# A change to a kernel

A Trainium2 kernel in raw Bass. Each change is traced through the code before it is run; then its result is given, and at the end why.

## The inputs

From the reference program:

~~~python
D_MODEL = 2048
BATCH = 1
SEQ = 256
DEPTH = 1
D_MIX = D_MODEL
SSD_WIDTH = D_MIX // 2
ATT_WIDTH = D_MIX - SSD_WIDTH
SSD_HEAD_DIM = 64
SSD_HEADS = SSD_WIDTH // SSD_HEAD_DIM
SSD_GROUPS = 2
SSD_STATE = 128
SSD_CHUNK = 128
CONV_WIDTH = 4
CONV_CH = SSD_WIDTH + 2 * SSD_GROUPS * SSD_STATE
ATT_HEAD_DIM = 64
ATT_HEADS = ATT_WIDTH // ATT_HEAD_DIM
ATT_KV_HEADS = 4
ATT_GROUP = ATT_HEADS // ATT_KV_HEADS
KV_WIDTH = ATT_KV_HEADS * ATT_HEAD_DIM
CMP_BLOCK = 32
CMP_STRIDE = 16
CMP_HIDDEN = 256
SEL_BLOCK = 64
N_SELECT = 16
WINDOW = 512
Q_BLOCK = 128
N_BRANCH = 3
ROPE_THETA = 500000.0
ROPE_DIM = ATT_HEAD_DIM // 4
D_FF = -((-8 * D_MODEL) // (3 * 256)) * 256
NORM_EPS = 1e-6
NEG_INF = -1e30
FORCE_SCORE = 1e4
IN_WIDTHS = (SSD_WIDTH, CONV_CH, SSD_HEADS, ATT_WIDTH, KV_WIDTH, KV_WIDTH, KV_WIDTH, KV_WIDTH, KV_WIDTH, KV_WIDTH, ATT_HEADS * N_BRANCH)
D_IN = sum(IN_WIDTHS)
D_MIX_2 = D_MODEL
D_FOX = D_MIX_2 // 2
D_HGRN = D_MIX_2 - D_FOX
FOX_HEADS = 8
def setup_inputs(seed=0):
    out = dict(first_inputs(seed))
    for name, value in second_inputs(seed + 1).items():
        if name != "x":
            out[name + "_2"] = value
    return out
def setup_inputs(seed=0):
    import zlib
    import numpy as np
    out = dict(_drawn_inputs(seed))
    spreads = {}
    factors = {'conv_b': 2.723,
     'cmp_pe_k': 8.0,
     'g_mix_pre_2': 2.698,
     'g_hgrn_out_2': 34.892,
     'g_mix_post_2': 32.732,
     'g_ffn_pre_2': 41.439,
     'conv_b_2': 40.329,
     'g_ffn_post_2': 187.303,
     'g_ple_in_2': 189.705,
     'g_ple_post_2': 200.0}
    for name, (base, spread) in spreads.items():
        noise = np.random.default_rng([zlib.crc32(name.encode()), seed]).standard_normal(out[name].shape)
        drawn = base * np.exp(spread * noise) if base else spread * noise
        out[name] = jnp.asarray(drawn.astype(out[name].dtype))
    for name, factor in factors.items():
        out[name] = (out[name] * factor).astype(out[name].dtype)
    return out
~~~

## The kernel

This version passes the check below. Parts that the changes do not touch are left out, as marked.

~~~python
from contextlib import ExitStack
import numpy as np
import concourse.bass as bass
from concourse import mybir
F32 = mybir.dt.float32
F32R = mybir.dt.float32r
U8 = mybir.dt.uint8
ALU = mybir.AluOpType
ACT = mybir.ActivationFunctionType
AX = mybir.AxisListType
ds = bass.ds
P = 128
TOK = 256
NT = TOK // P
D = 2048
KT = D // P
# ... lines 17 to 26 left out
CMP_BLOCK, CMP_STRIDE, CMP_HID = 32, 16, 256
NCMP = (TOK - CMP_BLOCK) // CMP_STRIDE + 1
# ... lines 29 to 51 left out
C_COS = C_CMP + NT * NCMP
# ... lines 53 to 60 left out
def constants():
# ... lines 62 to 70 left out
    for t in range(NT):
        pos = t * P + i
        end = np.arange(NCMP) * CMP_STRIDE + CMP_BLOCK - 1
        c[:, C_CMP + t * NCMP:C_CMP + (t + 1) * NCMP] = end[None, :] <= pos[:, None]
# ... lines 75 to 101 left out
def plan():
    full = lambda w, n: [(w, c * CW, CW) for c in range(n)]
    pairs = lambda a, b, off: [x for c in range(NFF) for x in ((a, c * CW, CW), (b, off + c * CW, CW))]
    table = [
        ("in1", [("w_in", c0, w) for c0, w in IN1], KT),
        ("out1", full("w_out", 4), KT),
        ("ffn1", pairs("w_gate", "w_up", 0), KT),
        ("down1", full("w_down", 4), FKT),
        ("in2", [("w_in_2", c0, w) for c0, w in IN2], KT),
        ("out2", full("w_out_2", 4), KT),
        ("ffn2", pairs("w_up_2", "w_up_2", FF), KT),
        ("down2", full("w_down_2", 4), FKT),
        ("proj", full("w_ple_proj_2", 4), PLE // P),
        ("ple", full("w_ple_gate_2", 4), KT),
# ... lines 116 to 124 left out
def two_blocks(nc, a, upto=99):
# ... lines 126 to 128 left out
    with ctx:
        def at(name, shape, dt, offset):
            size = int(np.prod(shape[1:])) * (1 if dt == U8 else 4)
            assert offset % 32 == 0 and offset + size <= nc.sbuf_usable_end, (name, offset + size)
            return nc.alloc_sbuf_tensor_at(name, shape, dt, offset=offset)
# ... lines 134 to 141 left out
        AH = at("AH", [P, KT, TOK], F32R, o_a)
        AL = at("AL", [P, KT, TOK], F32R, o_a + KT * TOK * 4)
# ... lines 144 to 147 left out
        o_c = o_a + 2 * KT * TOK * 4
        C = at("C", [P, C_N], F32, o_c)
# ... lines 150 to 160 left out
        SM = at("SM", [P, 16], F32, o_c)
        o_c += 64
        EPSC = at("EPSC", [P, 8], F32, o_c)
        o_c += 32
        PS = at("PS", [P, NT, 4], F32, o_c)
        o_c += 32
        GP = at("GP", [P, D], F32, o_c)
        o_gp = (o_c + 511) // 512 * 512
        o_b = o_gp + D * 4
        XN = at("XN", [P, NT, D], F32, o_b)
        OH2 = at("OH2", [P, KT, TOK], F32R, o_b + NT * D * 4)
        OL2 = at("OL2", [P, KT, TOK], F32R, o_b + NT * D * 4 + KT * TOK * 4)
        XT = at("XT", [P, NT, SSD_W], F32, o_gp)
        MF = at("MF", [P, len(LEVELS) * P], F32, o_gp)
        PCT = at("PCT", [P, 2, NT, 2, P], F32, o_gp)
        ZS = at("ZS", [P, NT, W_KS], F32, o_gp + 4096)
        QT = at("QT", [P, 8, TOK], F32, o_b)
        QU0 = at("QU0", [P, 4, TOK], F32, o_b + 4096)
        KTT = at("KTT", [P, 2, NKV, TOK], F32, o_b + 8192)
        M = at("M", [P, NT, SSD_H, P], F32, o_b)
        OHS = at("OHS", [P, 8, TOK], F32R, o_b)
        OLS = at("OLS", [P, 8, TOK], F32R, o_b + 8192)
        S = at("S", [P, 3, 2, 2, TOK], F32, o_b + 16384)
        PT = at("PT", [P, 2, 2, 4, P], F32, o_b + 28672)
        XD = at("XD", [P, NT, SSD_W], F32, o_b + 16384)
        XS = at("XS", [P, SSD_W], F32, o_b + 24576)
        STA = at("STA", [P, SSD_G, CW], F32, o_b + 28672)
        YOFF = at("YOFF", [P, SSD_W], F32, o_b + 32768)
        JUNK = at("JUNK", [P, NT, SSD_W], F32, o_b + 16384)
        OHA = at("OHA", [P, 8, TOK], F32R, o_b + 36864)
        OLA = at("OLA", [P, 8, TOK], F32R, o_b + 45056)
        W1K = at("W1K", [P, KT, CMP_HID], F32, o_b + 16384)
        W1V = at("W1V", [P, KT, CMP_HID], F32, o_b + 32768)
        KVD = at("KVD", [P, 2, NT, NKV, 2, HD], F32, o_b + 49152)
        KSD = at("KSD", [P, NT, NKV, 2, HD], F32, o_b + 49152)
        BD = at("BD", [P, NKV, 4, HD], F32, o_b + 53248)
        KFK = at("KFK", [P, KT, 60], F32, o_b + 57344)
        KFV = at("KFV", [P, KT, 60], F32, o_b + 61184)
# ... lines 199 to 205 stand in the diff
        HK = at("HK", [P, 2, 60], F32, o_x + 10368)
        W2K = at("W2K", [P, 2, 2, HD], F32, o_x + 4096)
        W2V = at("W2V", [P, 2, HD], F32, o_x + 5120)
        RK = at("RK", [P, 4, NKV, ROPE_HALF], F32, o_x + 5632)
        KCB = at("KCB", [P, NKV, 32], F32, o_x + 10880)
        CBM = at("CBM", [P, NT * SSD_G, P], F32, o_x + 9216)
        YS = at("YS", [P, NT, SSD_W], F32, o_x)
        BT = at("BT", [P, SSD_G, P], F32, o_x + 8192)
        o_z = o_x + 12416
        ZZ = at("ZZ", [P, NT, SSD_W], F32, o_z)
        VR = at("VR", [P, 6, P], F32, o_z)
        ZW = at("ZW", [P, NT, 2 * W_KW], F32, o_z)
        ZC = at("ZC", [P, NT, W_KC], F32, o_z + 3072)
        PC = at("PC", [P, NT, 8, 32], F32, o_z + 4480)
        AT = at("AT", [P, 224], F32, o_z + 6528)
        CX = at("CX", [P, 64], F32, o_z + 7424)
        CM = at("CM", [P, NT, NCMP], F32, o_z + 7680)
        o_q = o_z + 8192
        ZQ0 = at("ZQ0", [P, NT, W_Q], F32, o_q)
        ZQ1 = at("ZQ1", [P, NT, W_Q], F32, o_q + 4096)
        QU1 = at("QU1", [P, 4, TOK], F32, o_q)
        AL_ = at("AL_", [P, 2, 8, P], F32, o_q)
        SD = at("SD", [P, 16, 16], F32, o_q + 8192)
        in1_homes = [ZC[:], ZQ0[:], ZS[:], ZW[:, :, 0:W_KW], ZW[:, :, W_KW:2 * W_KW], ZQ1[:]]
        in1_homes += [ZX[:, :, i * W_XB:(i + 1) * W_XB] for i in (3, 2, 1, 0)] + [ZZ[:, :, 0:CW], ZZ[:, :, CW:2 * CW]]
        def in1_home(c):
            return in1_homes[c]
        GATES = ZW[:, :, O_GATE - O_KW:O_GATE - O_KW + 3 * NH]
        DTS = ZX[:, :, CONV1:CONV1 + SSD_H]
        NM, SUM = AT[:, 96:160], AT[:, 160:224]
        FH = at("FH", [P, FKT, TOK], F32R, o_b)
        FL = at("FL", [P, FKT, TOK], F32R, o_b + FKT * TOK * 4)
        SG = at("SG", [P, NT, CW], F32, o_gp)
        HT = at("HT", [P, NT, CW], F32, o_gp + 4096)
        UT = at("UT", [P, NT, CW], F32, o_gp)
        GC = at("GC", [P, 4, TOK], F32, o_gp + 4096)
        UC = at("UC", [P, 4, TOK], F32, o_b + 2 * FKT * TOK * 4)
        Z2 = at("Z2", [P, NT, D_IN2], F32, o_b)
# ... lines 244 to 267 left out
        GS = at("GS", [P, NT, CW], F32, o_b + NT * D * 4 + 2 * KT * TOK * 4)
        pg = ctx.enter_context(nc.psum_tensor("pg", [P, 4, CW], F32))
        pt = ctx.enter_context(nc.psum_tensor("pt", [P, 4, CW], F32))
# ... lines 271 to 279 left out
        bc_landed, p_landed, cmpw_landed, gain_landed = sem("bc_landed"), sem("p_landed"), sem("cmpw_landed"), sem("gain_landed")
# ... lines 281 to 289 left out
        kc_turned, kflat, hid_sum, hid_act = sem("kc_turned"), sem("kflat"), sem("hid_sum"), sem("hid_act")
# ... lines 291 to 305 left out
        q_turned, q_out, cs_sum, cs_ready, cs_exp = sem("q_turned"), sem("q_out"), sem("cs_sum"), sem("cs_ready"), sem("cs_exp")
# ... lines 307 to 339 left out
        def bc(ap, *shape):
            return ap.to_broadcast([P, *shape])
# ... lines 342 to 413 left out
        def _(pool):
# ... lines 415 to 434 left out
            def load_w1(w, dst, i, step):
                pool.wait_ge(step_used, step)
                rows = slice(i * (D // 4), (i + 1) * (D // 4))
                load(dst[:, 4 * i:4 * i + 4, :], a[w][0, rows].rearrange("(k p) n -> p k n", p=P), cmpw_landed)
            def twice(dst, z, c0):
                for t in range(NT):
                    for h in range(NKV):
                        src = z[:, t, c0 + h * HD:c0 + (h + 1) * HD].unsqueeze(1).to_broadcast([P, 2, HD])
# ... lines 443 to 445 left out
            def rope(z):
                for t in range(NT):
                    x = z[:, t, 0:NKV * HD].rearrange("p (h d) -> p h d", d=HD)
                    x1, x2 = x[:, :, 0:ROPE_HALF], x[:, :, ROPE_HALF:2 * ROPE_HALF]
                    cs = bc(C[:, C_COS + t * ROPE_HALF:C_COS + (t + 1) * ROPE_HALF].unsqueeze(1), NKV, ROPE_HALF)
                    sn = bc(C[:, C_SIN + t * ROPE_HALF:C_SIN + (t + 1) * ROPE_HALF].unsqueeze(1), NKV, ROPE_HALF)
# ... lines 452 to 461 left out
            if upto >= 2:
# ... lines 463 to 467 left out
                for i in range(4):
                    load_w1("cmp_w1_k", W1K, i, 10 + 2 * i)
                for i in range(4):
                    load_w1("cmp_w1_v", W1V, i, 18 + i)
                pool.wait_ge(step_used, 22)
                for i in range(2):
                    load(W2K[:, :, i, :], a["cmp_w2_k"][0].rearrange("(k p) n -> p k n", p=P), cmpw_landed)
                load(W2V[:], a["cmp_w2_v"][0].rearrange("(k p) n -> p k n", p=P), cmpw_landed)
# ... lines 476 to 505 left out
        def _(act):
# ... lines 507 to 514 left out
            def split(n, d=0, w=None):
# ... lines 516 to 521 left out
                A(whi[:, n % RING, 0:w], raw[:, n % RING, 0:w], ACT.Copy).then_inc(hi_ready, 1)
# ... lines 523 to 542 left out
            def evac_copy(dst, g, scale=1.0):
                def f(c, dc, used):
# ... lines 545 to 551 left out
                    A(dst[:, 0, ds(dc * CW + g["chunks"][c][1], w)], pg[:, b, 0:w], ACT.Copy, scale=scale).then_inc(chunk_out[0], 1)
                return f
            def evac_in1(c):
# ... lines 555 to 559 left out
                A(in1_home(c)[:, 0], in1_bank(c, 0)[:, 0:w], ACT.Copy, scale=SM[:, 4:5]).then_inc(chunk_out[0], 1)
# ... lines 561 to 577 left out
            def norm(i, src, n, junk, dst):
                squares(i, src, junk)
                take_root(i, n)
                if dst is not None:
                    act.wait_ge(rstd_ready, i + 1)
                    A(dst, src, ACT.Copy, scale=SM[:, 4:5]).then_inc(xn0, 1)
            def root_table():
                A(EPSC[:, 2:3], EPSC[:, 0:1], ACT.Sqrt)
            def prep(p, cols, hi, c, kt0=0):
                for g in (2 * c, 2 * c + 1):
                    act.wait_ge(turned, quarters(p) + g + 1)
                    src = pt[:, g % 4, :].rearrange("p (k n) -> p k n", k=2)
                    for k in range(2):
# ... lines 591 to 593 left out
                        ins = A(hi[:, kt - kt0, :], src[:, k, :], ACT.Copy, scale=sc)
# ... lines 595 to 597 left out
            def silu(k0, k1):
                act.wait_ge(cv_sum, 12 - k0)
                A(XC[:, k0:k1, :], XC[:, k0:k1, :], ACT.Silu).then_inc(cv_act, 1)
# ... lines 601 to 606 left out
            def z_gate(i):
                chunks_read(act, Z_IN + i)
                z = ZZ[:, :, i * CW:(i + 1) * CW]
                A(z, z, ACT.Silu).then_inc(z_silu, 1)
            def x_back(i):
                act.wait_ge(xt_turned, i + 1)
                act.wait_ge(consts_set, 3)
                if i:
                    A(BT[:].rearrange("p g n -> p (g n)"), pt[:, 2, 0:2 * P], ACT.Copy)
                A(XT[:, :, (1 - i) * CW:(2 - i) * CW], pt[:, 0:2, :], ACT.Copy).then_inc(xt_out, 1)
            def dt_exps():
                act.wait_ge(dt_u, 1)
                A(SD[:, 2:4, :], SD[:, 2:4, :], ACT.Exp, scale=-1.0).then_inc(dt_exp, 1)
                A(SD[:, 14, :], BV[:, B_ALOG:B_ALOG + 16], ACT.Exp).then_inc(dt_exp, 1)
            def dt_log():
                act.wait_ge(dt_u, 2)
                A(SD[:, 6:8, :], SD[:, 4:6, :], ACT.Ln).then_inc(dt_ln, 1)
            def decays():
                act.wait_ge(acum_ready, 1)
                A(SD[:, 11:13, :], SD[:, 11:13, :], ACT.Exp).then_inc(decay_col, 1)
            def seg_lower(n, h0, h1):
                t, g = n // 2, n % 2
                if n == 0 and h0 == 0:
                    act.wait_ge(adt_ready, 1)
                    act.wait_ge(q_turned, 10)
                if n >= 2:
                    act.wait_ge(seg_sum, n - 1)
                for h in range(h0, h1):
                    k = 8 * g + h
                    ins = A(AL_[:, g, h, :], C[:, C_LOW:C_LOW + P], ACT.Copy, scale=SD[:, 2 + t, k:k + 1])
                if h1 == 8:
                    ins.then_inc(seg_low, 1)
            def seg_decay(n):
                t, g = n // 2, n % 2
                act.wait_ge(seg_sum, n + 1)
                A(M[:, t, 8 * g:8 * g + 8, :], pt[:, 0:2, :].rearrange("p b (h n) -> p (b h) n", n=P), ACT.Exp).then_inc(seg_exp, 1)
            def states():
                act.wait_ge(st_sum, 1)
# ... lines 645 to 651 stand in the diff
                A(HK[:], hid[:, 0:2, 0:60], ACT.Copy).then_inc(hid_act, 1)
                act.wait_ge(zeroed, 2)
                for m in range(2):
                    for h in range(NKV):
                        x = hid[:, 2 + m, h * NCMP:(h + 1) * NCMP].unsqueeze(1).to_broadcast([P, 4, NCMP])
                        ins = A(HV[:, m, h, :, 0:NCMP], x, ACT.Copy)
                ins.then_inc(hid_act, 1)
            def cmp_keys():
                act.wait_ge(cmp_sum, 1)
                for e in range(2):
                    pr = slice(64 * e, 64 * e + 64)
                    A(KCB[pr, :, 16 * e:16 * e + NCMP], pt[pr, 1, 256:316].rearrange("p (h i) -> p h i", h=NKV), ACT.Copy)\
                        .then_inc(cmp_kv, 1)
            def q_copy(n):
                act.wait_ge(q_turned, n + 1)
                if n < 2:
                    dst, src = (QU0[:], QT[:, 0:4, :])[n], pt[:, 2 - 2 * n:4 - 2 * n, :].rearrange("p b (c n) -> p (b c) n", n=TOK)
                else:
                    x = (n - 2) % 4
                    dst, src = (QU1[:, x, :] if n < 6 else QT[:, 4 + x, :]), misc[:, 0:TOK]
                A(dst, src, ACT.Copy).then_inc(q_out, 1)
            def k_copy(b):
                act.wait_ge(k_turned, b + 1)
                A(KTT[:, b], pt[:, 2:4, :].rearrange("p b (c n) -> p (b c) n", n=TOK), ACT.Copy).then_inc(k_out, 1)
            def gate():
                chunks_read(act, GATE_IN)
                act.wait_ge(kc_turned, 4)
                A(AT[:, 0:96].rearrange("p (t g) -> p t g", t=2), GATES, ACT.Sigmoid).then_inc(gates, 1)
            def cs_soft(i):
                act.wait_ge(cs_ready, i + 1)
                A(SC[:], SC[:], ACT.Exp).then_inc(cs_exp, 1)
            def pc_copy(n):
                act.wait_ge(pc_turned, n + 1)
                if n == 0:
                    act.wait_ge(consts_set, 3)
                    A(PCT[:, 0].rearrange("p t k n -> p (t k n)"), pt[:, 2, :], ACT.Copy).then_inc(pct_ready, 1)
                else:
                    A(PCT[:, 1, n - 1].rearrange("p k n -> p (k n)"), misc[:, 0:TOK], ACT.Copy).then_inc(pct_ready, 1)
            def s_soft(u):
                nk = P * (1 + UNITS[u][1])
                act.wait_ge(s_max, u + 1)
                for j in range(4):
                    x = S[:, u % 3, j // 2, j % 2, 0:nk]
                    ins = A(x, x, ACT.Exp, bias=NM[:, 4 * u + j:4 * u + j + 1], scale=HD ** -0.5,
                            accum_out=SUM[:, 4 * u + j:4 * u + j + 1])
                ins.then_inc(s_exp, 1)
            def p_copy(v, kb):
# ... lines 699 to 701 left out
                A(PT[:, v % 2, kb], bank4(2), ACT.Copy).then_inc(p_out, 1)
            def o_high(v):
                b, t, kv = UNITS[v]
                act.wait_ge(o_sum, v + 1)
                A(OHA[:, 2 * kv:2 * kv + 2, t * P:(t + 1) * P], pt[:, 3, 0:TOK].rearrange("p (x n) -> p x n", x=2), ACT.Copy).then_inc(o_hi, 1)
# ... lines 707 to 813 left out
            def f1_hi(c, d):
                act.wait_ge(f_turned, c + d)
                A(FH[:, ds((d + c - 1) * 4, 4), :], pt[:, 0:2, :].rearrange("p b (c n) -> p (b c) n", n=TOK), ACT.Copy)\
                    .then_inc(f_hi, 1)
            def f1_silu(c, d):
# ... lines 819 to 824 left out
                for t in range(NT):
                    A(SG[:, t, :], pg[:, b + t, :], ACT.Silu, scale=SM[:, 4 + t:5 + t]).then_inc(chunk_out[t], 1)
            def f2_up(c, d):
# ... lines 828 to 830 left out
                A(UT[:, 0, :], pg[:, b, :], ACT.Copy, scale=SM[:, 4:5]).then_inc(chunk_out[0], 1)
                act.wait_ge(c_sum, 2 * c - 1 + d * 2)
                A(GC[:], GC[:], ACT.Silu).then_inc(c_silu, 1)
# ... lines 834 to 841 left out
            def f2_gate(c, d):
# ... lines 843 to 848 left out
                A(UT[:, 0, :], pg[:, b, :], ACT.Copy, scale=SM[:, 4:5]).then_inc(chunk_out[0], 1)
            def f2_hi(c, d):
                act.wait_ge(c_prod, c + d)
                A(FH[:, ds((d + c - 1) * 4, 4), :], UC[:], ACT.Copy).then_inc(f_hi, 1)
# ... lines 853 to 859 left out
            def fox_q():
                act.wait_ge(fq_turned, 1)
                A(QF[:], pt[:].rearrange("p b (c n) -> p (b c) n", n=TOK), ACT.Copy).then_inc(fq_out, 1)
# ... lines 863 to 867 left out
            def fox_sums():
                act.wait_ge(fc_sum, 1)
                A(CB[:], pt[:].rearrange("p b (c n) -> p (b c) n", n=TOK), ACT.Copy, scale=-1.0).then_inc(fc_out, 1)
            def fox(u):
# ... lines 872 to 879 left out
                if 1 <= u < 9:
# ... lines 881 to 884 left out
                    A(PF[:, (u - 1) % 2, :, 0:t + 1, :],
                      bank4(2).rearrange("p (j k) n -> p j k n", j=2)[:, :, 0:t + 1, :], ACT.Copy).then_inc(fp_out, 1)
# ... lines 887 to 895 left out
            def hgrn_sums():
                act.wait_ge(hc_sum, 1)
                A(CUM[:].rearrange("p t n -> p (t n)"), pt[:].rearrange("p b n -> p (b n)"), ACT.Copy).then_inc(hc_out, 1)
            def hgrn_q():
                act.wait_ge(hq_turned, 1)
                A(HQ[:].rearrange("p t n -> p (t n)"), pt[:].rearrange("p b n -> p (b n)"), ACT.Copy).then_inc(hq_out, 1)
# ... lines 902 to 914 left out
            def lv_copy(l):
                act.wait_ge(lv_sum, l + 2)
                b = lv_bank(l)
                if l == 0:
                    A(HX[:], pt[:, 0:2, :].rearrange("p b (h n) -> p (b h) n", n=P), ACT.Copy).then_inc(lv_copied, 1)
# ... lines 920 to 924 left out
                for m in range(64 // w):
                    r = slice(2 * w * m, 2 * w * m + w)
                    ins = A(dst[r, :, 2 * w * m + w:2 * w * (m + 1)], src[r, :, w * m:w * (m + 1)], ACT.Copy)
# ... lines 928 to 935 left out
            def hg_gate(i):
                chunks_read(act, G["in2"]["C"] + HG0_IN + i)
                x = Z2[:, :, O2_HG + i * CW:O2_HG + (i + 1) * CW]
                A(x, x, ACT.Silu).then_inc(hg_silu, 1)
            pre0 = lambda c: lambda: prep(0, lambda k: V_ATTN + k, AH, c)
            act.wait_ge(consts_set, 2)
            A(EPSC[:, 3:4], EPSC[:, 0:1], ACT.Copy)
# ... lines 943 to 1008 left out
            def p_parts():
                act.wait_ge(p_tr, 1)
                A(PH[:], pt[:, 3, :].rearrange("p (k n) -> p k n", k=2), ACT.Copy).then_inc(p_hi, 1)
# ... lines 1012 to 1025 left out
            def e_copy(c):
                act.wait_ge(step_used, p0["N"] + c + 1)
                for t in range(NT):
                    A(E[:, t, c * CW:(c + 1) * CW], e_bank(c, t), ACT.Copy).then_inc(e_out, 1)
# ... lines 1030 to 1080 left out
        def _(dve):
# ... lines 1082 to 1210 left out
            def kv_flat(b):
                dst, pe_ = (KFK, V_PEK) if b < 2 else (KFV, V_PEV)
                h0 = 2 * (b % 2)
                dve.wait_ge(kc_turned, 4)
                for l in range(2):
                    pr = slice(64 * l, 64 * l + 64)
                    src = pt[pr, b, :].rearrange("p (h a t l) -> p l h t a", h=2, l=2, t=8)[:, l]
                    for th in range(2):
                        for h in range(2):
                            o = dst[pr, 8 * th:8 * th + 8, (h0 + h) * NCMP:(h0 + h + 1) * NCMP]
                            pe2 = VT[pr, pe_ + 8 * th:pe_ + 8 * th + 8].unsqueeze(2).to_broadcast([64, 8, NCMP])
                            ins = V.tensor_tensor(o, src[:, h, :, th:th + NCMP], pe2, ALU.add)
# ... lines 1223 to 1234 left out
            def dt_abs():
                dve.wait_ge(bc_landed, 80)
                chunks_read(dve, XB_IN)
                bias = bc(BV[:, B_DT:B_DT + 16].unsqueeze(1), 2, 16)
# ... lines 1239 to 1246 left out
            def dt_rest():
# ... lines 1248 to 1257 left out
                V.tensor_tensor(dt2(2), dt2(4), bc(SD[:, 14, :].unsqueeze(1), 2, 16), ALU.mult).then_inc(adt_ready, 1)
# ... lines 1259 to 1264 left out
            def c_by_b():
                dve.wait_ge(cb_sum, 1)
                V.tensor_tensor(CBM[:], bank4(3), bc(C[:, C_TRI:C_TRI + P].unsqueeze(1), 4, P), ALU.mult).then_inc(cb_masked, 1)
            def decayed(n):
# ... lines 1269 to 1272 left out
                V.tensor_tensor(m, m, bc(CBM[:, 2 * t + g, :].unsqueeze(1), 8, P), ALU.mult).then_inc(m_ready, 1)
            def x_by_dt(i):
# ... lines 1275 to 1277 left out
                V.tensor_tensor(x(XD), x(XT), bc(SD[:, 0:2, 8 * g:8 * g + 8].unsqueeze(3), 2, 8, HD), ALU.mult).then_inc(xd_ready, 1)
            hd = lambda z: z.rearrange("p (h d) -> p h d", d=HD)
            def x_decayed():
                dve.wait_ge(xd_ready, 2)
                dve.wait_ge(decay_col, 1)
                V.tensor_tensor(hd(XS[:]), hd(XD[:, 0, :]), bc(SD[:, 11, :].unsqueeze(2), 16, HD), ALU.mult).then_inc(xs_ready, 1)
            def y_skip(t):
                link(V.tensor_tensor(hd(YS[:, t, :]), hd(XT[:, t, :]), bc(BV[:, B_DSK:B_DSK + 16].unsqueeze(2), 16, HD), ALU.mult))
# ... lines 1286 to 1291 left out
            def y_off():
                dve.wait_ge(yo_sum, 1)
                link(V.tensor_tensor(hd(YOFF[:]), pt[:, 2:4, :].rearrange("p b (h d) -> p (b h) d", d=HD),
                                     bc(SD[:, 12, :].unsqueeze(2), 16, HD), ALU.mult))
# ... lines 1296 to 1298 left out
            def cmp_values():
                dve.wait_ge(cmp_sum, 1)
                for h in range(NKV):
                    V.tensor_tensor(BD[:, h, :, :], bc(pt[:, 2, h * HD:(h + 1) * HD].unsqueeze(1), 4, HD),
                                    bc(C[:, C_BLK:C_BLK + 4].unsqueeze(2), 4, HD), ALU.mult).then_inc(cmp_kv, 1)
            def cmp_masks():
# ... lines 1305 to 1307 left out
                link(V.tensor_scalar(CM[:].rearrange("p t n -> p (t n)"), C[:, C_CMP:C_CMP + NT * NCMP], 1.0, 1e30, ALU.subtract, ALU.mult))
            def rope(i):
# ... lines 1310 to 1312 left out
                turn = lambda o: bc(C[:, o:o + NT * ROPE_HALF].rearrange("p (t d) -> p t d", t=NT).unsqueeze(2), NT, 8, ROPE_HALF)
# ... lines 1314 to 1321 left out
            def cs_scores(i):
                dve.wait_ge(cs_sum, i + 1)
                src = (pt[:, 0, 0:TOK], misc[:, 0:TOK])[i].rearrange("p (t h i) -> p t h i", t=NT, i=16)[:, :, :, 0:NCMP]
                for t in range(NT):
                    ins = V.scalar_tensor_tensor(SC[:, t], src[:, t], HD ** -0.5, bc(CM[:, t].unsqueeze(1), 8, NCMP), ALU.mult, ALU.add)
# ... lines 1327 to 1329 left out
                V.tensor_tensor(flat, flat, bc(CX[:, 0:16].unsqueeze(2), 16, NCMP), ALU.subtract).then_inc(cs_ready, 1)
            def cs_probs(i):
# ... lines 1332 to 1337 left out
                link(V.tensor_tensor(flat, flat, bc(CX[:, 16:32].unsqueeze(2), 16, NCMP), ALU.mult))
                if i:
                    dve.wait_ge(pc_turned, 1)
                m = bc(C[:, C_CMP:C_CMP + NT * NCMP].rearrange("p (t n) -> p t n", t=NT).unsqueeze(2), NT, 8, NCMP)
                V.tensor_tensor(PC[:, :, :, 0:NCMP], SC[:], m, ALU.mult).then_inc(pc_ready, 1)
            def s_masks(u):
# ... lines 1344 to 1350 left out
                mask = C[:, C_ZC + (0 if t else P):C_ZC + 2 * P].unsqueeze(1).unsqueeze(1)
# ... lines 1352 to 1356 left out
            def s_scale(v):
# ... lines 1358 to 1367 left out
                V.tensor_tensor(x, x, bc(co.unsqueeze(2), 4, nk), ALU.mult).then_inc(s_scaled, 1)
# ... lines 1369 to 1522 left out
            def fox_abs():
                chunks_read(dve, G["in2"]["C"] + F_IN)
                v, e = SF_[:, 0:16], SF_[:, 16:32]
                b8 = bc(BV[:, B_BF:B_BF + 8].unsqueeze(1), 2, 8)
# ... lines 1527 to 1535 left out
            def fox(u):
                if u == 0:
                    dve.wait_ge(fc_out, 1)
                if u < 8:
# ... lines 1540 to 1548 left out
                    link(V.tensor_tensor(y, y, bc(C[:, C_ZC + P:C_ZC + 2 * P].unsqueeze(1), 2, P), ALU.add))
# ... lines 1550 to 1552 left out
                if u >= 2:
# ... lines 1554 to 1558 left out
                    V.tensor_tensor(YF[:, t, hp * 256:(hp + 1) * 256].rearrange("p (j n) -> p j n", j=2),
                                    pt[:, 3, 0:256].rearrange("p (j n) -> p j n", j=2),
                                    bc(SF_[:, 100:102].unsqueeze(2), 2, P), ALU.mult).then_inc(fo_out, 1)
# ... lines 1562 to 1574 left out
            def lv_differ(l):
                if l == 0:
# ... lines 1577 to 1579 left out
                    link(V.tensor_tensor(x0, c0[:, :, 63:64].to_broadcast([P, 16, 64]), c0, ALU.subtract))
                    x0, c0 = (y[:, 0].rearrange("p (h a n) -> p h a n", h=8, a=2) for y in (LG[0], CUM))
                    V.tensor_tensor(x0[:, :, 0, :], x0[:, :, 0, :], c0[:, :, 1, 63:64].to_broadcast([P, 8, 64]), ALU.add)
                    x1, c1 = (y[:, 1].rearrange("p (h a n) -> p h a n", h=8, a=2) for y in (LG[0], CUM))
                    V.tensor_tensor(x1[:, :, 1, :], c1[:, :, 1, :], c1[:, :, 0, 63:64].to_broadcast([P, 8, 64]), ALU.add).then_inc(lv_diff, 1)
# ... lines 1585 to 1587 left out
                ref = c[:, :, :, 0, b - 1:b].to_broadcast([P, NT, W2 // (2 * b), b])
# ... lines 1589 to 1607 left out
            def lv_diagonal():
# ... lines 1609 to 1611 left out
                mask = bc(MK[:, 7 * P:8 * P].unsqueeze(1), 8, P)
# ... lines 1613 to 1615 left out
            def lv_take(l):
# ... lines 1617 to 1624 left out
                V.copy_predicated(dst, bc(mask.unsqueeze(1), 16, n, b), src).then_inc(lv_taken, 1)
            def ho_gain():
                for t in range(NT):
                    dve.wait_ge(ho_out, t + 1)
                    V.tensor_tensor(heads(YO)[:, t], ho_banks(t), bc(BV[:, B_GO:B_GO + P].unsqueeze(1), 8, P), ALU.mult)\
# ... lines 1630 to 1633 left out
            def ho_norm():
# ... lines 1635 to 1637 left out
                r = HN[:, 0:16].rearrange("p (t h) -> p t h", t=2).unsqueeze(3).to_broadcast([P, NT, 8, P])
# ... lines 1639 to 1646 left out
            def vectors():
# ... lines 1648 to 1651 left out
                g = VT[:, V_GMIX:V_GMIX + KT]
                V.tensor_tensor(g, g, VT[:, V_FIN:V_FIN + KT], ALU.mult).then_inc(vec_ready, 1)
# ... lines 1654 to 1790 left out
        def _(pe):
            mm, tr = nc.tensor.matmul, nc.tensor.transpose
            no = lambda *_: None
            def step(n, d, b, kt0, w, first, last, hi=AH, lo=AL):
                pe.wait_ge(lo_ready, n + 1 + d)
                for k in range(SK):
                    wh = whi[:, n % RING, k * w:(k + 1) * w]
                    wl = wlo[:, n % RING, k * w:(k + 1) * w]
                    for t in range(NT):
# ... lines 1800 to 1802 left out
                        mm(o, xh, wh, start=first and k == 0, stop=False)
                        mm(o, xh, wl, start=False, stop=False)
                        ins = mm(o, xl, wh, start=False, stop=last and k == SK - 1)
# ... lines 1806 to 1822 left out
            def last_two(n, b, kt0, hi, lo):
                for t in range(NT):
                    o = pg[:, b + t, :]
                    for i in range(2):
                        if t == 0:
                            pe.wait_ge(lo_ready, n + i + 1)
                        for k in range(SK):
# ... lines 1830 to 1833 left out
                            mm(o, xh, wh, start=False, stop=False)
                            mm(o, xh, wl, start=False, stop=False)
                            ins = mm(o, xl, wh, start=False, stop=i == 1 and k == SK - 1)
# ... lines 1837 to 1840 left out
            def step_in1(n):
# ... lines 1842 to 1844 left out
                for t in range(NT):
# ... lines 1846 to 1848 left out
                    for k in range(SK):
# ... lines 1850 to 1853 left out
                        mm(o, xh, wh, start=j == 0 and k == 0, stop=False)
                        mm(o, xh, wl, start=False, stop=False)
                        ins = mm(o, xl, wh, start=False, stop=j == 7 and k == SK - 1)
                ins.then_inc(step_used, 1)
            def turn(p, src, c):
                for g in (2 * c, 2 * c + 1):
                    if g >= 4:
                        pe.wait_ge(a_lo, quarters(p) + g - 3)
                    for k in range(2):
                        for t in range(NT):
                            ins = tr(pt[:, g % 4, (2 * k + t) * P:(2 * k + t + 1) * P], src(2 * g + k, t), ident)
# ... lines 1865 to 1902 left out
            def kv_turn():
                pe.wait_ge(vec_ready, 3)
                pe.wait_ge(kv_twice, 1)
                for b in range(4):
                    for h in range(2):
                        for t in range(NT):
                            src = KVD[:, b // 2, t, 2 * (b % 2) + h].rearrange("p a d -> p (a d)")
                            ins = tr(pt[:, b, h * TOK + t * P:h * TOK + (t + 1) * P], src, ident)
                    ins.then_inc(kc_turned, 1)
            def q_half(z, b):
                for x in range(4):
                    for t in range(NT):
                        ins = tr(pt[:, b + x // 2, (x % 2) * TOK + t * P:(x % 2) * TOK + (t + 1) * P], z[:, t, x * P:(x + 1) * P], ident)
                ins.then_inc(q_turned, 1)
            def q_first():
                chunks_read(pe, Q0_IN)
                pe.wait_ge(kflat, 4)
                q_half(ZQ0, 2)
            def q_rotated():
                pe.wait_ge(roped, 1)
                q_half(ZQ0, 0)
            def q_tile(n):
                x = n % 4
                if n == 0:
                    chunks_read(pe, Q1_IN)
                if n == 4:
                    pe.wait_ge(roped, 2)
                    pe.wait_ge(cs_read, 2)
                pe.wait_ge(q_out, 2 + n)
                for t in range(NT):
                    ins = tr(misc[:, t * P:(t + 1) * P], ZQ1[:, t, x * P:(x + 1) * P], ident)
                ins.then_inc(q_turned, 1)
            def k_turn(b):
                pe.wait_ge(k_twice, b + 1)
                if b == 0:
                    pe.wait_ge(q_out, 1)
                else:
                    pe.wait_ge(cmp_kv, 6)
                for kv in range(NKV):
                    for t in range(NT):
# ... lines 1943 to 1961 stand in the diff
                pe.wait_ge(k_out, 1)
                for m in range(2):
                    mm(pt[:, 1, 256:316], W2K[:, m].rearrange("p a d -> p (a d)"), HK[:, m, :], start=m == 0, stop=m == 1)
                for h in range(NKV):
                    for m in range(2):
                        ins = mm(pt[:, 2, h * HD:(h + 1) * HD], HV[:, m, h].rearrange("p g i -> p (g i)"), W2V[:, m, :],
                                 start=m == 0, stop=m == 1)
                ins.then_inc(cmp_sum, 1)
            def cs(i):
                if i == 0:
                    pe.wait_ge(cmp_kv, 6)
                else:
                    pe.wait_ge(q_out, 6)
                dst, q = ((pt[:, 0, 0:TOK], QU0), (misc[:, 0:TOK], QU1))[i]
                for t in range(NT):
                    for x in range(4):
                        c0 = t * P + x * 32
                        ins = mm(dst[:, c0:c0 + 32], q[:, x, t * P:(t + 1) * P], KCB[:, 2 * i + x // 2, :], start=True, stop=True)
                ins.then_inc(cs_sum, 1)
            def pc_turn(i, ts, dst):
                pe.wait_ge(pc_ready, i + 1)
                if i:
                    pe.wait_ge(q_out, 10)
                    pe.wait_ge(pct_ready, 1 + ts[0])
                else:
                    pe.wait_ge(k_out, 2)
                for n, t in enumerate(ts):
                    for k in range(2):
                        c0 = (2 * n + k) * P
                        ins = tr(dst[:, c0:c0 + P], PC[:, t, 4 * k:4 * k + 4, :].rearrange("p h i -> p (h i)"), ident)
                ins.then_inc(pc_turned, 1)
            def scores(u):
                b, t, kv = UNITS[u]
                nk = P * (1 + t)
                if u == 0:
                    pe.wait_ge(cs_read, 1)
                    pe.wait_ge(q_out, 2)
                    pe.wait_ge(k_out, 1)
# ... lines 2000 to 2003 left out
                if kv >= 2:
                    pe.wait_ge(q_out, 4 + 2 * kv)
                for x in range(2):
                    for e in range(2):
                        pr = slice(64 * e, 64 * e + 64)
                        ins = mm(pt[:, e, x * nk:(x + 1) * nk], QT[pr, 2 * kv + x, t * P:(t + 1) * P], KTT[pr, b, kv, 0:nk],
                                 start=True, stop=True)
                ins.then_inc(s_sum, 1)
            def p_turn(v, kb):
# ... lines 2013 to 2018 left out
                for j in range(4):
                    ins = tr(pt[:, 2, j * P:(j + 1) * P], S[:, v % 3, j // 2, j % 2, kb * P:(kb + 1) * P], ident)
                ins.then_inc(p_turned, 1)
            def p_values(v):
# ... lines 2023 to 2028 left out
                for kb in range(1 + t):
                    for e in range(2):
                        ins = mm(dst[64 * e:64 * e + 64, :], o[0][:, kb, o[1] + kv * HD:o[1] + (kv + 1) * HD],
                                 PT[:, v % 2, kb, 2 * e:2 * e + 2, :].rearrange("p x n -> p (x n)"),
                                 start=b == 0 and kb == 0, stop=b == 1 and kb == t)
                if b == 0:
                    pe.wait_ge(pct_ready, 1 if kv < 2 else 3)
                    for j in range(4):
                        e, x = j % 2, j // 2
                        ins = mm(dst[64 * e:64 * e + 64, x * P:(x + 1) * P], BD[:, kv, j, :], PCT[:, kv // 2, t, kv % 2, :],
                                 start=False, stop=False)
                ins.then_inc(o_sum, 1)
            def conv_turn(i):
# ... lines 2042 to 2055 left out
                for t in range(NT):
                    ins = tr(dst[:, t * P:(t + 1) * P], ZX[:, t, kt * P:(kt + 1) * P], ident)
                ins.then_inc(cv_turned, 1)
            def a_sums():
                pe.wait_ge(adt_ready, 1)
                pe.wait_ge(cv_sum, 5)
                for t in range(NT):
                    mm(misc[:, 16 * t:16 * t + 16], tri, SD[:, 2 + t, :], start=True, stop=True)
                mm(misc[:, 32:48], ONES[:], SD[:, 2, :], start=True, stop=True).then_inc(acum_sum, 1)
            def segments(n):
# ... lines 2066 to 2071 left out
                for h in range(8):
                    ins = mm(pt[:, h // 4, (h % 4) * P:(h % 4 + 1) * P], AL_[:, g, h, :], tri, start=True, stop=True)
                ins.then_inc(seg_sum, 1)
            def c_by_b():
                pe.wait_ge(cv_act, 1)
                pe.wait_ge(cv_sum, 10)
                for t in range(NT):
                    for g in range(SSD_G):
                        ins = mm(pt[:, 3, (2 * t + g) * P:(2 * t + g + 1) * P], XC[:, 8 + g, t * P:(t + 1) * P],
                                 XC[:, 10 + g, t * P:(t + 1) * P], start=True, stop=True)
                ins.then_inc(cb_sum, 1)
            def x_back(i):
                if i == 0:
                    pe.wait_ge(seg_exp, 4)
                else:
                    pe.wait_ge(cv_act, 2)
                    pe.wait_ge(xt_out, 1)
                    pe.wait_ge(cv_sum, 12)
                    for g in range(SSD_G):
                        tr(pt[:, 2, g * P:(g + 1) * P], XC[:, 8 + g, 0:P], ident)
                for t in range(NT):
                    for k in range(4):
                        ins = tr(pt[:, t, k * P:(k + 1) * P], XC[:, 4 - 4 * i + k, t * P:(t + 1) * P], ident)
                ins.then_inc(xt_turned, 1)
            def diagonal(t):
                pe.wait_ge(m_ready, 2 * t + 2)
                if t == 0:
                    pe.wait_ge(xd_ready, 2)
                    pe.wait_ge(xt_out, 2)
                else:
                    pe.wait_ge(yd_read, 1)
                for h in range(SSD_H):
                    ins = mm(pt[:, h // 8, (h % 8) * HD:(h % 8 + 1) * HD], M[:, t, h, :], XD[:, t, h * HD:(h + 1) * HD],
                             start=True, stop=True)
                ins.then_inc(yd_sum, 1)
            def states():
                pe.wait_ge(xs_ready, 1)
                pe.wait_ge(cb_masked, 1)
                for g in range(SSD_G):
                    ins = mm(pt[:, 2 + g, :], BT[:, g, :], XS[:, g * CW:(g + 1) * CW], start=True, stop=True)
                ins.then_inc(st_sum, 1)
            def y_off():
                pe.wait_ge(st_ready, 1)
                for g in range(SSD_G):
                    ins = mm(pt[:, 2 + g, :], XC[:, 10 + g, P:TOK], STA[:, g, :], start=True, stop=True)
                ins.then_inc(yo_sum, 1)
            def ssd_tiles(k, t):
                return YS[:, t, k * P:(k + 1) * P]
            def side(n):
                if n == 10:
                    vectors()
                if n == 13:
                    kv_turn()
                if n == 18:
# ... lines 2126 to 2133 stand in the diff
                    hid_turn()
                if n == 37:
                    cmp()
                if n == 39:
                    k_turn(1)
                if n == 40:
                    cs(0)
                if n == 45:
                    pc_turn(0, (0, 1), pt[:, 2, :])
                if 50 <= n <= 53:
                    q_tile(n - 50)
                if n == 55:
                    cs(1)
                if 57 <= n <= 60:
                    q_tile(n - 53)
                if n in (61, 62):
                    pc_turn(1, (n - 61,), misc)
                for u in range(16):
                    s = unit_step(u)
                    if n == s:
                        scores(u)
                    if n == s + 5 and UNITS[u][1]:
                        p_turn(u, 0)
                    if n == s + 6:
                        p_turn(u, UNITS[u][1])
                    if n == s + 7:
                        p_values(u)
                if n == 73:
                    a_sums()
                if n in SEG_STEPS:
                    segments(SEG_STEPS.index(n))
                for i in range(12):
                    if n == CONV_STEPS[i]:
                        conv_turn(i)
                if n == 84:
                    c_by_b()
                    x_back(0)
                if n == 88:
# ... lines 2172 to 2190 left out
            def f1_turn(c, d):
# ... lines 2192 to 2194 left out
                for k in range(4):
                    for t in range(NT):
                        ins = tr(pt[:, k // 2, (k % 2) * TOK + t * P:(k % 2) * TOK + (t + 1) * P], HT[:, t, k * P:(k + 1) * P], ident)
# ... lines 2198 to 2207 left out
            def f2_turn(b0, nth):
                for k in range(4):
                    for t in range(NT):
                        ins = tr(pt[:, b0 + k // 2, (k % 2) * TOK + t * P:(k % 2) * TOK + (t + 1) * P], UT[:, t, k * P:(k + 1) * P], ident)
# ... lines 2212 to 2246 left out
            def turn_part(p, g):
                if g >= 4:
                    pe.wait_ge(a_lo, quarters(p) + g - 3)
                for k in range(2):
                    for t in range(NT):
                        ins = tr(pt[:, g % 4, (2 * k + t) * P:(2 * k + t + 1) * P], h_tiles(2 * g + k, t), ident)
# ... lines 2253 to 2265 left out
            def fox_q():
# ... lines 2267 to 2269 left out
                for h in range(8):
                    for t in range(NT):
                        ins = tr(pt[:, h // 2, (h % 2) * TOK + t * P:(h % 2) * TOK + (t + 1) * P], Z2[:, t, h * P:(h + 1) * P], ident)
                ins.then_inc(fq_turned, 1)
            def fox_k():
                chunks_read(pe, G["in2"]["C"] + K_IN)
                pe.wait_ge(fq_out, 1)
                for h in range(8):
                    for t in range(NT):
                        ins = tr(pt[:, h // 2, (h % 2) * TOK + t * P:(h % 2) * TOK + (t + 1) * P],
                                 Z2[:, t, O2_K + h * P:O2_K + (h + 1) * P], ident)
                ins.then_inc(fq_turned, 1)
            def fox_sums(h0):
                pe.wait_ge(fk_out, 1)
                pe.wait_ge(lf_ready, 2)
                for h in range(h0, h0 + 4):
                    l0, l1 = (bc(SF_[:, 32 + 8 * t + h:33 + 8 * t + h], P) for t in range(NT))
                    o = pt[:, h // 2, (h % 2) * TOK:(h % 2 + 1) * TOK]
                    mm(o[:, 0:P], l0, tri, start=True, stop=True)
                    mm(o[:, P:TOK], l0, ONES[:], start=True, stop=False)
                    ins = mm(o[:, P:TOK], l1, tri, start=False, stop=True)
                if h0:
                    ins.then_inc(fc_sum, 1)
            def fox(u):
# ... lines 2294 to 2299 left out
                if u < 8:
# ... lines 2301 to 2304 left out
                    for j in range(2):
                        h = 2 * hp + j
                        ins = mm(pt[:, u % 2, j * nk:(j + 1) * nk], QF[:, h, t * P:(t + 1) * P], KF2[:, h, 0:nk], start=True, stop=True)
                    ins.then_inc(fs_sum, 1)
                if 1 <= u <= 8:
# ... lines 2310 to 2313 left out
                    for j in range(2):
                        for kb in range(1 + t):
                            ins = tr(pt[:, 2, (2 * j + kb) * P:(2 * j + kb + 1) * P], SF[:, (u - 1) % 2, j, kb * P:(kb + 1) * P], ident)
                    ins.then_inc(fp_turned, 1)
                if u >= 2:
# ... lines 2319 to 2323 left out
                    for j in range(2):
                        o = O2_V + (2 * hp + j) * P
                        for kb in range(1 + t):
                            ins = mm(pt[:, 3, j * P:(j + 1) * P], PF[:, v % 2, j, kb, :], Z2[:, kb, o:o + P],
# ... lines 2328 to 2331 left out
            def hgrn_sums():
                pe.wait_ge(hg_lf, 2)
                for t in range(NT):
                    for h in range(8):
                        c0 = O2_HF + h * P
                        ins = mm(head_place(t, h), Z2[:, t, c0:c0 + P], tri64, start=True, stop=True)
                ins.then_inc(hc_sum, 1)
            def hgrn_k():
                pe.wait_ge(hc_out, 1)
                for t in range(NT):
                    for h in range(8):
                        ins = tr(head_place(t, h), KB[:, t, h * P:(h + 1) * P], ident)
                ins.then_inc(hk_turned, 1)
            def hgrn_q():
                chunks_read(pe, G["in2"]["C"] + HQ_IN)
                pe.wait_ge(hk_out, 1)
                for t in range(NT):
                    for h in range(8):
                        ins = tr(head_place(t, h), Z2[:, t, O2_HQ + h * P:O2_HQ + (h + 1) * P], ident)
                ins.then_inc(hq_turned, 1)
            def lv_diagonal():
                pe.wait_ge(hq_out, 1)
                for t in range(NT):
                    for h in range(8):
                        ins = mm(head_place(t, h), HKT[:, t, h * P:(h + 1) * P], HQ[:, t, h * P:(h + 1) * P], start=True, stop=True)
                ins.then_inc(lv_sum, 1)
            def lv_level(l):
# ... lines 2359 to 2365 left out
                if l == 0:
                    for h in range(8):
                        ins = mm(head_place(0, h), LG[0][:, 0, h * P:(h + 1) * P], LG[0][:, 1, h * P:(h + 1) * P], start=True, stop=True)
                else:
                    b = LEVELS[l - 1]
                    for t in range(NT):
                        for h in range(8):
                            g = LG[l % 2][:, t, h * P:(h + 1) * P]
                            ins = mm(pt[:, lv_bank(l) + t, h * 64:(h + 1) * 64], g, g.rearrange("p (m a b) -> p m a b", a=2, b=b)[:, :, 1, :],
                                     start=True, stop=True)
                ins.then_inc(lv_sum, 1)
            def hgrn_out():
# ... lines 2378 to 2380 left out
                for t in range(NT):
                    for h in range(8):
                        v = [Z2[:, i, O2_HI + h * P:O2_HI + (h + 1) * P] for i in range(NT)]
                        if t:
                            mm(head_place(t, h), HX[:, h, :], v[0], start=True, stop=False)
                        ins = mm(head_place(t, h), HS[:, t, h * P:(h + 1) * P], v[t], start=not t, stop=True)
# ... lines 2387 to 2389 left out
            tr(pg[:, 0, 0:16], VR[0:16, 0, :], C[0:16, 0:16]).then_inc(vec_turned, 1)
            def vectors():
                pe.wait_ge(vec_landed, 14 * 16)
                tr(pt[:, 0, 0:116], VR[0:116, 0, :], C[0:116, 0:116])
                tr(pt[:, 0, 116:196], VR[0:80, 1, :], C[0:80, 0:80])
                for j in range(4):
                    ins = tr(pt[:, 1, 88 * j:88 * j + 88], VR[0:88, 2 + j, :], C[0:88, 0:88])
# ... lines 2397 to 2454 left out
            def turn_p(c):
                def before(j):
                    if c == 1 and j == 1:
                        pe.wait_ge(p_landed, 16)
                        for k in range(2):
                            for t in range(NT):
                                ins = tr(pt[:, 3, (2 * k + t) * P:(2 * k + t + 1) * P], PIN[:, t, k * P:(k + 1) * P], ident)
# ... lines 2462 to 2467 left out
            def proj(c):
# ... lines 2469 to 2472 left out
                for k in range(SK):
                    wh = whi[:, n % RING, k * CW:(k + 1) * CW]
                    wl = wlo[:, n % RING, k * CW:(k + 1) * CW]
                    for t in range(NT):
# ... lines 2477 to 2479 left out
                        mm(o, xh, wh, start=k == 0, stop=False)
                        mm(o, xh, wl, start=False, stop=False)
                        ins = mm(o, xl, wh, start=False, stop=k == SK - 1)
# ... lines 2483 to 2515 left out
def at_step(n):
    return divmod(n, KT // SK)
# ... lines 2518 to 2545 left out
~~~

## The check

Each version is built for the chip and then run in the instruction-level simulator with its race detector on. The run must end, and the outputs must be finite and agree with the reference within bounds. A version can fail by a data race, a semaphore race, a deadlock, NaN or inf, wrong values, a read of memory that it has not written, or a refusal by the build. The simulator fills memory that was never written with NaN and refuses most reads of bytes that still belong to an earlier tile.

## Change 1, to the kernel above

~~~diff
--- before.py
+++ after.py
@@ -199,7 +199,7 @@
         XC = at("XC", [P, CK1, TOK], F32, o_b + 53248)
         o_x = o_b + 65536
         ZX = at("ZX", [P, NT, 4 * W_XB], F32, o_x)
-        HT_ = at("HT_", [P, 2 * CMP_HID], F32, o_x)
+        HT_ = at("HT_", [P, CMP_HID], F32, o_x)
         RT = at("RT", [P, 4, NT, 8, ROPE_HALF], F32, o_x + 2048)
         HV = at("HV", [P, 2, NKV, 4, 32], F32, o_x + 6272)
         SC = at("SC", [P, NT, 8, NCMP], F32, o_x + 6272)
@@ -645,7 +645,8 @@
                 A(STA[:], pt[:, 2:4, :], ACT.Copy).then_inc(st_ready, 1)
             def hid_silu():
                 act.wait_ge(hid_sum, 1)
-                A(HT_[0:60, :], pt[0:60, 0, :], ACT.Silu).then_inc(hid_act, 1)
+                A(HT_[0:60, :], pt[0:60, 0, 0:CMP_HID], ACT.Silu)
+                A(HT_[64:124, :], pt[64:124, 0, 0:CMP_HID], ACT.Silu).then_inc(hid_act, 1)
             def hid_out():
                 act.wait_ge(hid_turned, 1)
                 hid = pt[:, 1, 0:256].rearrange("p (b c) -> p b c", c=64)
@@ -1943,19 +1944,18 @@
                         src = KSD[:, t, kv].rearrange("p a d -> p (a d)")
                         ins = tr(pt[:, 2 + kv // 2, (kv % 2) * TOK + t * P:(kv % 2) * TOK + (t + 1) * P], src, ident)
                 ins.then_inc(k_turned, 1)
-            def hidden(i):
-                if i == 0:
-                    pe.wait_ge(cmpw_landed, 16 * 11)
-                    pe.wait_ge(q_out, 2)
-                w, x = ((W1K, KFK), (W1V, KFV))[i]
+            def hidden():
+                pe.wait_ge(cmpw_landed, 16 * 11)
+                pe.wait_ge(q_out, 2)
                 for k in range(KT):
-                    ins = mm(pt[0:60, 0, i * CMP_HID:(i + 1) * CMP_HID], x[:, k, :], w[:, k, :], start=k == 0, stop=k == KT - 1)
-                if i:
-                    ins.then_inc(hid_sum, 1)
+                    mm(pt[0:60, 0, 0:CMP_HID], KFK[:, k, :], W1K[:, k, :], start=k == 0, stop=k == KT - 1)
+                    ins = mm(pt[64:124, 0, 0:CMP_HID], KFV[:, k, :], W1V[:, k, :], start=k == 0, stop=k == KT - 1)
+                ins.then_inc(hid_sum, 1)
             def hid_turn():
                 pe.wait_ge(hid_act, 1)
                 for i in range(4):
-                    ins = tr(pt[:, 1, i * 64:i * 64 + 60], HT_[0:60, i * P:(i + 1) * P], C[0:60, 0:60])
+                    r = slice(64 * (i // 2), 64 * (i // 2) + 60)
+                    ins = tr(pt[:, 1, i * 64:i * 64 + 60], HT_[r, (i % 2) * P:(i % 2 + 1) * P], C[r, r])
                 ins.then_inc(hid_turned, 1)
             def cmp():
                 pe.wait_ge(hid_act, 3)
@@ -2126,8 +2126,8 @@
                     q_first()
                 if n == 21:
                     q_rotated()
-                if n in (28, 29):
-                    hidden(n - 28)
+                if n == 29:
+                    hidden()
                 if n == 31:
                     k_turn(0)
                 if n == 35:
~~~

### Trace

1. The diff in order.
 - `HT_` shrinks from [P, 512] to [P, 256] F32 at `o_x`, so it covers 1024 bytes instead of 2048.
 - `hid_silu` goes from one ACTIVATE on partitions 0:60, 512 columns, to two of 256 columns on partitions 0:60 and 64:124 of `pt` bank 0. `hid_act` still rises by 1.
 - `hidden` goes from two calls to one. The K group writes `pt[0:60, 0, 0:256]` and the V group `pt[64:124, 0, 0:256]`, interleaved over k.
 - `hid_turn` takes i=0,1 from partitions 0:60 and i=2,3 from 64:124, with identity `C[r, r]`. All four go to bank 1.
 - `side` calls `hidden()` at n=29 only.

2. Space and aliasing. `HT_` shrinks, so there is no growth. Its bytes are `o_x` to `o_x`+1024, while `RT` starts at +2048 and `W2K` at +4096. The new rows 64:124 lie over the first columns of `ZX` at t=0. Those are filled later by the ACT evacuation, `A(in1_home(c)[:, 0], ...)`. `hid_out` waits `hid_turned` 1 earlier on that same ACT queue, so the PE has read `HT_` before then, as far as the printed order shows. This closes.

3. Waits of `hidden`. Pool signals `cmpw_landed` for 4 K loads, 4 V loads, 2 `W2K` loads and 1 `W2V` load: 11 × 16 = 176, the value waited for. Pool's last gate is `step_used` 22, which steps before n=29 supply. `q_out` 2 shows that `q_copy(1)` has read `pt[:, 0:2]`. Both waits are kept, and `hid_sum` is still incremented once. Does moving the K half from n=28 to n=29 lose an order? No printed side call uses bank 0 between 28 and 29, and the K half now merely starts later. This closes.

4. Interleaved groups in bank 0. At k=0, the K matmul has start=True on partitions 0:60 (quadrants 0 and 1), then V has start=True on 64:124 (quadrants 2 and 3). Does the second start clear the first group's bits? The Trainium skill, on the PSUM buffer, gives the zero region as the bank times the quadrants written, so the groups are independent. At k=7 both accumulate, and at k=15 both stop. Each side ends with `KFK.T @ W1K` or `KFV.T @ W1V`. Both matmuls contract over all 128 partitions and differ only in column tile (0 and 64). Column tiles may share a bank on disjoint partitions. The operand shape fits: 60 stationary columns, output start 64. `hid_sum` sits on the last matmul, and matmuls complete in order. This closes.

5. The two ACTIVATEs. The input `pt[64:124, 0, 0:256]` has 60 partitions and so does the output `HT_[64:124, :]`. Both start at 64. All input columns are written by step 4. The first ACTIVATE carries no increment, but the ACT queue is strict FIFO and the second carries `hid_act`. Partitions 60:64 and 124:128 are never written; `hid_turn` reads 0:60 and 64:124 only. No NaN enters from there.

6. Transpose values. For i=0, `r` is 0:60 and the columns are 0:128. For i=1, `r` is 0:60 with columns 128:256. For i=2, `r` is slice(64, 124) with columns 0:128; for i=3, columns 128:256. The identity `C[64:124, 64:124]` must be a diagonal block. `C[0:116, 0:116]` serves `vectors` as an identity, which puts the identity at column 0; its last columns are built in left-out lines, and `ident` is used at full width elsewhere. Outputs land at columns 0, 64, 128 and 192 of bank 1, 60 wide, where `hid_out` reads them: `hid[:, 0:2]` for K and `hid[:, 2 + m]` for V. The values are those of the earlier layout.

7. Where the array does these transposes. Data and identity for i=0,1 start at partition 0 with 60 rows, so they occupy row tile 0 of 64 rows. Those for i=2,3 start at partition 64, which makes row tile 64. Formerly all four started at 0. Does any wait separate i=1 from i=2? The loop is `for i in range(4)` with one `ins = tr(...)` per trip. The only wait is `pe.wait_ge(hid_act, 1)` in front, and `hid_turned` is raised only after i=3.

8. Does PE queue order suffice between i=1 and i=2? Both write `pt[:, 1, ...]` on all 128 partitions: i=1 columns 64:124, i=2 columns 128:188. The Trainium skill's PSUM page says different row tiles cannot access one bank at the same time, that software must synchronise them, and that two such TensorE writes of one tiling mode into one bank × quadrant raise the collision. Its TensorE page says tiles in different row groups run concurrently, with starts about 4 ns apart. Disjoint columns do not help, since the conflict goes by bank × quadrant. Nothing in the loop closes this.

9. Comparison with the passing row-tiled code. `scores` takes `pr = slice(64 * e, 64 * e + 64)` for both operands and writes `pt[:, e, ...]`, so row tile 0 goes to bank 0 and row tile 64 to bank 1, never mixed. `p_values` mixes output halves `dst[64 * e:64 * e + 64, :]` in one bank, but contracts over full partitions, which makes column tiles only. `vectors` starts every transpose at partition 0. No printed passing line sends two different row tiles into one bank without a wait, so `hid_turn` introduces a new kind of access.

10. Remaining places. `cmp` writes bank 1 columns 256:316 after `hid_act` 3. That count is one from `hid_silu`, one after the `HK` copy and one after the last `HV` copy, and the copies wait for `hid_turned`. So `cmp` is ordered behind all four transposes and their readers. There is no cycle: `hid_silu` waits `hid_sum`, `hid_turn` waits `hid_act`, and `hid_out` waits `hid_turned`, each raised earlier.

11. Weighing. Counts, shapes, zero regions and values close. What remains is the pair i=1, i=2 of `hid_turn`: row tiles 0 and 64 write bank 1 in the same quadrants with no semaphore between them. That holds on every schedule, because the two are neighbours in the loop. The forecast is a PSUM bank conflict reported as a race. The doubt is whether the detector tracks row tiles within one PE queue; if it does not, the numbers would come out right.

Verdict before the run: it fails with a data race (chance of passing: 27 in 100).

### Result

The version failed with a data race.

~~~text
PsumBankConflict: PSUM bank conflict (core 0): PE WRITE(pt) and the earlier PE WRITE(pt) both use PSUM bank 5, partitions 0-31, and nothing orders them: the earlier instruction is PE instruction #533 and engine PE is only synchronized with PE instructions through #495. PSUM collision: two Tensor Engine matmuls from different row tiles (stationary operands at SBUF partitions 0 and 64, tiling mode 64x128) write the same PSUM bank quadrant (partitions 0-127 and 0-127) without ordering. The PE array runs different row tiles of one tiling mode concurrently; on trn2 this is NRT error 1004 (PSUM_COLLISION) at 4 or more fp32 columns per matmul and silently wrong sums at 1-2 columns.
Prior Instruction I-7901 :  PE Matmult out=[dt.float32@pt_set+576:[[2048, 128], [1, 60]]] in=[dt.float32@C_59_set:[[834, 60], [1, 60]], dt.float32@HT__100_set+128:[[256, 60], [1, 128]]] start_tensor_calc=True stop_tensor_calc=True is_transpose=True tile_size=(64, 128) tile_position=(0, 0) 
Current Instruction I-7902 :  PE Matmult out=[dt.float32@pt_set+640:[[2048, 128], [1, 60]]] in=[dt.float32@C_59_set+53440:[[834, 60], [1, 60]], dt.float32@HT__100_set+16384:[[256, 60], [1, 128]]] start_tensor_calc=True stop_tensor_calc=True is_transpose=True tile_size=(64, 128) tile_position=(64, 0) 
~~~

## Trying a fix

Steps 7, 8 and 11 found it: PE #533 is i=1 (`pt`+576, row tile 0), the current instruction is i=2 (`pt`+640, row tile 64), both in `pt` bank 1, the message's bank 5. Separate banks cure it, as in `scores`; bank 0 is free once `hid_act` reaches 1.

~~~diff
--- before.py
+++ after.py
@@ -650,10 +650,10 @@
             def hid_out():
                 act.wait_ge(hid_turned, 1)
-                hid = pt[:, 1, 0:256].rearrange("p (b c) -> p b c", c=64)
+                hid, hid_v = (pt[:, b, 0:256].rearrange("p (b c) -> p b c", c=64) for b in (1, 0))
                 A(HK[:], hid[:, 0:2, 0:60], ACT.Copy).then_inc(hid_act, 1)
                 act.wait_ge(zeroed, 2)
                 for m in range(2):
                     for h in range(NKV):
-                        x = hid[:, 2 + m, h * NCMP:(h + 1) * NCMP].unsqueeze(1).to_broadcast([P, 4, NCMP])
+                        x = hid_v[:, 2 + m, h * NCMP:(h + 1) * NCMP].unsqueeze(1).to_broadcast([P, 4, NCMP])
                         ins = A(HV[:, m, h, :, 0:NCMP], x, ACT.Copy)
                 ins.then_inc(hid_act, 1)
@@ -1956,5 +1956,5 @@
                 for i in range(4):
                     r = slice(64 * (i // 2), 64 * (i // 2) + 60)
-                    ins = tr(pt[:, 1, i * 64:i * 64 + 60], HT_[r, (i % 2) * P:(i % 2 + 1) * P], C[r, r])
+                    ins = tr(pt[:, 1 - i // 2, i * 64:i * 64 + 60], HT_[r, (i % 2) * P:(i % 2 + 1) * P], C[r, r])
                 ins.then_inc(hid_turned, 1)
             def cmp():
~~~

Row tile 0 now writes only bank 1 and row tile 64 only bank 0. `hid_act` 1 follows both reads of bank 0 and, through `hid_sum`, the matmuls that filled it. The next printed user, `cs(0)`, waits for `cmp_kv` 6, behind `cmp` and `hid_act` 3, so the `HV` copies are done. No count or space changes. A left-out user of bank 0, or another fault behind this one, is the remaining risk, and it looks small. Chance of passing: 90 in 100.

The patched version passed the check.

The run confirms that the collision is gone and the values agree; it was not run on a chip. The patch cures the fault: row tile 0 writes only bank 1 and row tile 64 only bank 0, with no added wait or semaphore, and nothing of the change is given up. It does occupy a second bank for the turned values. That no left-out line uses bank 0 meanwhile rests on this run alone.

## Why change 1 failed

The deciding rule comes from the PSUM page of the Trainium skill: two row tiles of one tiling mode must not write one bank × quadrant unordered, and PE queue order does not separate them. Before the change all four transposes of `hid_turn` started at partition 0, so they shared one row tile and queue order was enough.

A chip would be harmed: the message gives error 1004 at 4 or more fp32 columns per matmul, and these transposes have 60 output columns (not run).

The trace in hindsight. The forecast was right, and by the real cause. Steps 7 and 8 decided it. Step 6 left the identity block at `C[64:124, 64:124]` to left-out lines; the message confirms only its address, and the patched version, which uses the same `C[r, r]` and passes, supports its values. The result settles step 11's doubt: the detector does track row tiles within the PE queue. The trace named no second fault, and the run of the patched version showed none.

To carry over. When a change moves some matmul or transpose operands to another start partition, list the row tile, output bank and output quadrants of each PE write that no wait separates from them; different row tiles of one tiling mode need different banks, different quadrants of one bank, or a semaphore wait or an explicit drain between them, even at disjoint columns.
